# A change to a kernel

A Trainium2 kernel in raw Bass. Each change is traced through the code before it is run; then its result is given, and at the end why.

## The inputs

From the reference program:

~~~python
D_MODEL = 1024
BATCH = 1
SEQ = 512
DEPTH = 1
MEM_LEN = 256
CONV_CH = D_MODEL
CONV_K = 31
DIFF_HEADS = D_MODEL // 128
DIFF_HEAD_DIM = 64
DIFF_V_DIM = 2 * DIFF_HEAD_DIM
DIFF_WIDTH = DIFF_HEADS * DIFF_V_DIM
X_HEADS = 4
X_HEAD_DIM = D_MODEL // X_HEADS
X_WIDTH = X_HEADS * X_HEAD_DIM
N_BRANCH = 3
Q_BLOCK = 128
IN_SIZES = (
    2 * CONV_CH,
    CONV_CH,
    DIFF_WIDTH,
    DIFF_WIDTH,
    DIFF_WIDTH,
    DIFF_WIDTH,
    X_WIDTH,
    X_WIDTH,
    N_BRANCH * D_MODEL,
)
IN_COLS = sum(IN_SIZES)
IN_SPLITS = tuple(int(c) for c in np.cumsum(IN_SIZES)[:-1])
MIX_A = D_MODEL // 2
MIX_B = D_MODEL - MIX_A
CHUNK = 128
A_GROUPS = 4
A_GROUP_DIM = MIX_A // A_GROUPS
B_HEAD_DIM = 64
B_HEADS = MIX_B // B_HEAD_DIM
LORA_W = 64
LORA_A = 64
LORA_G = 160
RWKV_COLS = 3 * MIX_B + LORA_W + LORA_A + LORA_G
IN_COLS_2 = 2 * MIX_A + RWKV_COLS
FFN_HIDDEN = ((8 * D_MODEL + 3 * 256 - 1) // (3 * 256)) * 256
ALPHA = (2 * DEPTH) ** 0.25
LN_EPS = 1e-5
def setup_inputs(seed=0):
    out = dict(first_inputs(seed))
    for name, value in second_inputs(seed + 1).items():
        if name != "x":
            out[name + "_2"] = value
    return out
def setup_inputs(seed=0):
    import zlib
    import numpy as np
    out = dict(_drawn_inputs(seed))
    spreads = {}
    factors = {'mem_norm_g': 8.0,
     'conv_dw_b': 7.106,
     'conv_ln_g': 5.176,
     'conv_ln_b': 31.511,
     'diff_qn_g': 4.538,
     'diff_kn_g': 4.833,
     'lambda_q1': 3.237,
     'lambda_q2': 200.0,
     'diff_subln_g': 4.407,
     'x_qn_g': 8.0,
     'x_kn_g': 8.0,
     'emb_ln_b_2': 2.793,
     'b_ada_2': 4.839,
     'sg_ln_g_2': 29.589,
     'sg_ln_b_2': 64.0,
     'b_s_2': 7.138,
     'w_up_2': 8.0,
     'a0_2': 8.0,
     'a_up_2': 3.065,
     'k_k_2': 182.474,
     'k_a_2': 8.0,
     'r_k_2': 3.428,
     'lnx_g_2': 28.423,
     'lnx_b_2': 64.0,
     'ln1_b_2': 2.82,
     'ln2_b_2': 2.905}
    for name, (base, spread) in spreads.items():
        noise = np.random.default_rng([zlib.crc32(name.encode()), seed]).standard_normal(out[name].shape)
        drawn = base * np.exp(spread * noise) if base else spread * noise
        out[name] = __import__('jax').numpy.asarray(drawn.astype(out[name].dtype))
    for name, factor in factors.items():
        out[name] = (out[name] * factor).astype(out[name].dtype)
    return out
~~~

## The kernel

This version passes the check below. Parts that the changes do not touch are left out, as marked.

~~~python
import itertools
import math
import numpy as np
import concourse.bass as bass
from concourse import mybir
FP32 = mybir.dt.float32
FP32R = mybir.dt.float32r
ACT = mybir.ActivationFunctionType
ALU = mybir.AluOpType
AX = mybir.AxisListType.X
P = 128
D = 1024
# ... lines 13 to 15 left out
TT = S // P
# ... lines 17 to 36 left out
RAW, SPLIT = 4, 3
# ... lines 38 to 45 left out
GAINS_AT = (5, 8, 11, 14)
# ... lines 47 to 52 left out
ROW_SPOT = {"emb": "even", "ln1": "odd", "ln2": "even", "sg": "sg"}
# ... lines 54 to 95 left out
        for half, pair in KEY_PAIRS.get(n, ()):
# ... lines 97 to 99 left out
    for half in range(2):
# ... lines 101 to 125 left out
    for half in range(2):
# ... lines 127 to 132 left out
    for half in range(2):
# ... lines 134 to 151 left out
    def up(self, *key):
        self.count += self.step
        if self.counting:
            assert key not in self.value, key
            self.value[key] = self.count
        assert self.value[key] == self.count, key
        return self.sem, self.step
    def at(self, *key):
        return self.sem, self.value.get(key, 1) if self.counting else self.value[key]
# ... lines 161 to 165 left out
    def up(self):
        self.count += 1
        return self.sem, 1
    def last(self):
        return self.sem, self.count
# ... lines 171 to 200 left out
        self.nc, self.at, self.end = nc, at, end
# ... lines 202 to 218 left out
def build(nc, dram, out):
    plan = unit_plan()
    index = {entry[0]: n for n, entry in enumerate(plan)}
    weights_of = [n for n, entry in enumerate(plan) if entry[2] != "A"]
    by_half = {index[label, n]: (label, n) for n in range(1, FT) for label in ("ffn_g", "ffn_u")}
# ... lines 224 to 229 left out
    by_pool = set(weights_of[SPLIT:turn_of[index["xq", 2]]])
    signals, chains, rings = [], [], []
    def signal(name, step=1):
        signals.append(Signal(nc.alloc_semaphore(name), step))
        return signals[-1]
# ... lines 235 to 247 left out
    for n in range(SPLIT):
        parts[(turn_of[index["ffn_out", 0]] + n) % SPLIT] = usable.pair(f"weight{n}", [P, UNIT])
# ... lines 250 to 313 left out
    x_rows = [second(f"x_rows{t}", [P, D]) for t in range(TT)]
# ... lines 315 to 369 left out
    ln_rows = [here(f"ln_rows{n}", [P, S]) for n in range(2)]
# ... lines 371 to 379 left out
    ln_rows += [here(f"ln_rows{n}", [P, S]) for n in range(2, 4)]
# ... lines 381 to 433 left out
        at = COLUMN_AT[name] + n
# ... lines 435 to 451 left out
    def key_turned_bank(h, c):
        return key_places["xk turned", h][:, cut(c, M)]
    def head_rows(m):
        return slice((m % 2) * HALF, (m % 2 + 1) * HALF)
    def cut(n, size=P):
        return slice(n * size, (n + 1) * size)
    def grid(ap, c=P):
        return ap.rearrange("p (n c) -> p n c", c=c)
    def by_part(ap, part):
        return ap.rearrange("p (n two) c -> p two n c", two=2)[:, part]
    def spread(ap, n):
        return ap.rearrange("p (o c) -> p o c", o=1).broadcast_to([P, n, ap.shape[1]])
    def corner(part):
        return cut(part, CHUNK), cut(part, CHUNK)
    consts = signal("consts_ready")
    pool_own = chain("pool_own")
    act_own = chain("act_own")
    dve_own = chain("dve_own")
    columns_loaded = signal("columns_loaded", 16)
    raw_loaded = [signal(f"raw{n}_loaded", 16) for n in range(RAW)]
    weight_hi, weight_lo, ada_done = signal("weight_hi"), signal("weight_lo"), signal("ada_done")
    weight_lo_pool = signal("weight_lo_pool")
    product = signal("product")
    taken = {"act": signal("taken_act"), "dve": signal("taken_dve")}
    x_loaded = [signal(f"x{t}_loaded", 16) for t in range(TT)]
    mem_loaded = [signal(f"mem{t}_loaded", 16) for t in range(MT)]
    again_loaded = [signal(f"x_again{t}_loaded", 16) for t in range(TT)]
    c_loaded, lam_loaded = signal("c_loaded", 16), signal("lam_loaded", 16)
    ws_loaded, lora_loaded = signal("ws_loaded", 16), signal("lora_loaded", 16)
    rows_loaded = signal("rows_loaded", 16)
    stored, modulated, modulated_odd = signal("out_stored", 16), signal("modulated"), signal("modulated_odd")
    weight_scaled, last_mean = signal("weight_scaled"), signal("last_mean")
    silu_row_ready = signal("silu_row_ready")
    rooted, row_squared = signal("row_rooted"), signal("row_squared")
    turned, turned_hi, turned_lo = signal("turned"), signal("turned_hi"), signal("turned_lo")
    conv_tapped, conv_done = signal("conv_tapped"), signal("conv_done")
    conv_mean, conv_centred = signal("conv_mean"), signal("conv_centred")
    conv_parts, conv_parts_out = signal("conv_parts"), signal("conv_parts_out")
    conv_sq, conv_summed, conv_r = signal("conv_sq"), signal("conv_summed"), signal("conv_r")
    conv_normed, conv_silu, conv_gated = signal("conv_normed"), signal("conv_silu"), signal("conv_gated")
    branch_hi, branch_lo = signal("branch_hi"), signal("branch_lo")
    y_added, y_hi, y_lo = signal("y_added"), signal("y_hi"), signal("y_lo")
    norm_sq, norm_sum, norm_r = signal("norm_sq"), signal("norm_sum"), signal("norm_r")
    squares_added = signal("squares_added")
    norm_hi, norm_lo = signal("norm_hi"), signal("norm_lo")
    key_rooted, key_rows, key_turned = signal("key_rooted"), signal("key_rows"), signal("key_turned")
    v_hi, v_lo = signal("v_hi"), signal("v_lo")
    score, top, tops_ready = signal("score"), signal("top"), signal("tops_ready")
    expd, mixed = signal("expd"), signal("mixed")
    p_turned, p_hi, p_lo = signal("p_turned"), signal("p_hi"), signal("p_lo")
    value, o_sq, o_sum = signal("o_value"), signal("o_sq"), signal("o_sum")
    o_r, o_normed, o_gated = signal("o_r"), signal("o_normed"), signal("o_gated")
    lam_sum, lam_exp, bias_ready = signal("lam_sum"), signal("lam_exp"), signal("bias_ready")
    row_ready, row_stat, row_root = signal("row_ready"), signal("row_stat"), signal("row_root")
    fold_ready = signal("fold_ready")
    masks_ready, wsp_hi, wsp_lo, ws_kept = signal("masks_ready"), signal("wsp_hi"), signal("wsp_lo"), signal("ws_kept")
    sg_gelu, sg_hi, sg_lo = signal("sg_gelu"), signal("sg_hi"), signal("sg_lo")
    sg_mixed, sg_out, ya_hi, ya_lo = signal("sg_mixed"), signal("sg_out"), signal("ya_hi"), signal("ya_lo")
    shift_own, shift_done, lora_ready = signal("rwkv_own_token"), signal("rwkv_shifted"), signal("lora_ready")
    pe_f, act_f, dve_f = signal("feature_pe"), signal("feature_act"), signal("feature_dve")
    pe_c, act_c, dve_c = signal("chunk_pe"), signal("chunk_act"), signal("chunk_dve")
    levels_ready, ident_ready = signal("levels_ready"), signal("ident_ready")
    pe_s, act_s, dve_s = signal("state_pe"), signal("state_act"), signal("state_dve")
    yb_hi, yb_lo = signal("yb_hi"), signal("yb_lo")
    diagonal, gate_sum, gate_row = signal("gate_diagonal"), signal("gate_sum"), signal("gate_row")
    hidden_hi, hidden_lo, hidden_done = signal("ffn_hi"), signal("ffn_lo"), signal("ffn_hidden")
    summed, sum_hi, sum_lo = signal("h3_summed"), signal("h3_sum_hi"), signal("h3_sum_lo")
    weight_summed, part_hi, part_lo = signal("weight_summed"), signal("part_hi"), signal("part_lo")
    part_lo_pool = signal("part_lo_pool")
    used, seven_act, seven_dve = signal("part_used"), signal("seven_act"), signal("seven_dve")
    gate_taken = signal("whole_gate_taken")
    moved = signal("residual_moved")
# ... lines 524 to 530 stand in the diff
        pe.matmul(o, lhs[0], rhs[1], start=False, stop=False, skip_group_check=onto)
        return pe.matmul(o, lhs[1], rhs[0], start=False, stop=stop, skip_group_check=onto)
    def activate(act, o, i, func, bias=0.0, scale=1.0, accum=None):
        if func in (ACT.Exp, ACT.Ln) and table[0] != LN_EXP:
            act.preload_act_table_set(LN_EXP)
            table[0] = LN_EXP
        elif func not in (ACT.Exp, ACT.Ln, ACT.Copy, ACT.Square, ACT.Identity):
            table[0] = func
        if accum is None:
            return act.activation(o, i, func, bias=bias, scale=scale)
        return act.activation(o, i, func, bias=bias, scale=scale, accum_out=accum)
    def exp_table(act):
        act.preload_act_table_set(LN_EXP)
        table[0] = LN_EXP
    def given_back(u):
        label = plan[u][0]
        if label[0] in TILES and label[0] != "ffn_out" and label[-1] == KT // 2 - 1:
            return product.at(*label[:-1], "tile", TILES[label[0]] - 1)
        return product.at(*label)
    def weight_parts(u):
        return early_parts[plan[u][0]] if plan[u][0] in EARLY else parts[turn_of[u] % SPLIT]
    def last_in(slot):
        return half_order[slot - len(half_slots)]
    def feed_hi(act, count=1):
        for _ in range(count):
            n = progress["hi"]
            if n == len(fed):
                return
            progress["hi"] += 1
            u = fed[n]
            act.wait_ge(*(weight_scaled.at(u) if plan[u][0][0] == "ffn_out" else raw_loaded[u % RAW].at(u)))
            if plan[u][0] == EARLY[0]:
                act.wait_ge(*y_lo.at(KT - 1))
            elif plan[u][0] == EARLY[2]:
                act.wait_ge(*yb_lo.at(FW - 1))
            elif plan[u][0][0] == "ffn_out" and plan[u][0][1] < SPLIT:
                act.wait_ge(*used.at(*last_in(2 * plan[u][0][1])))
                act.wait_ge(*used.at(*last_in(2 * plan[u][0][1] + 1)))
            elif plan[u][0] not in EARLY and turn_of[u] >= SPLIT:
                act.wait_ge(*given_back(in_turn[turn_of[u] - SPLIT]))
            act.activation(weight_parts(u)[0][:, :], raw[u % RAW][:, :], ACT.Copy).then_inc(*weight_hi.up(u))
    def lo_ready(u):
        return weight_lo_pool.at(u) if u in by_pool else weight_lo.at(u)
    def split_lo(engine, u, ready):
        hi, lo = weight_parts(u)
        engine.wait_ge(*weight_hi.at(u))
        engine.tensor_tensor(lo[:, :], raw[u % RAW][:, :], view(hi[:, :]), ALU.subtract).then_inc(*ready.up(u))
    def feed_lo(dve, count=1):
        for _ in range(count):
            while progress["lo"] < len(plan):
                u = progress["lo"]
                progress["lo"] += 1
                if u in by_half:
                    continue
                slot = raw[u % RAW][:, :]
                if plan[u][2] == "A":
                    _, v, k = plan[u][0]
                    dve.wait_ge(*raw_loaded[u % RAW].at(u))
                    if v == 0 and k == 0:
                        dve.wait_ge(*silu_row_ready.at())
                    dve.scalar_tensor_tensor(out=slot, in0=slot, scalar=1.0, in1=silu_row[:, :], op0=ALU.mult, op1=ALU.mult,
                                             accum_out=mod[:, v, k:k + 1]).then_inc(*ada_done.up(u))
                    continue
                if u + 1 < len(plan) and plan[u + 1][0][0] == "ffn_out":
                    dve_scale(dve, u + 1)
                if u not in by_pool:
                    split_lo(dve, u, weight_lo)
                break
    def dve_scale(dve, u):
        dve.wait_ge(*raw_loaded[u % RAW].at(u))
        for half in range(2):
# ... lines 602 to 605 left out
    def sync_program(sp):
# ... lines 607 to 623 left out
        for t in range(TT - 1):
            sp.wait_ge(*row_ready.at("ln2", t, 1))
            sp.dma_start(out[cut(t), :], x_rows[t][:, :]).then_inc(*stored.up(t))
        for half in range(2):
            sp.wait_ge(*row_ready.at("ln2", TT - 1, half))
            sp.dma_start(out[cut(TT - 1), cut(half, 512)], x_rows[TT - 1][:, cut(half, 512)]).then_inc(*stored.up(TT - 1, half))
        sp.wait_ge(*stored.at(TT - 1, 1))
    def pool_program(pool):
        pool.memset(ident[:, :], 0.0).then_inc(*pool_own.up())
        pool.memset(ones_all[:, :], 1.0).then_inc(*pool_own.up())
        pool.memset(ones_head[:, :], 0.0).then_inc(*pool_own.up())
        pool.memset(mean_of_32[:, :], 1.0 / 32).then_inc(*pool_own.up())
        pool.memset(EPS6, 1e-6).then_inc(*pool_own.up())
        pool.memset(EPS5, 1e-5).then_inc(*pool_own.up())
        pool.memset(EPSG, 64e-5).then_inc(*pool_own.up())
        pool.memset(SHIFT, 0.5 * LOG2_SHIFT * math.log(2.0)).then_inc(*pool_own.up())
        for n in range(2):
            pool.memset(u_pad[n][:, 0:PAD], 0.0).then_inc(*pool_own.up())
        pool.wait_ge(*pool_own.last())
        pool.memset(ones_head[0:HALF, 0:HALF], 1.0).then_inc(*pool_own.up())
        pool.memset(ones_head[HALF:P, HALF:P], 1.0).then_inc(*pool_own.up())
        pool.wait_ge(*pool_own.last())
# ... lines 646 to 657 left out
        pool.iota(distance[:, :], pattern=[[1, S]], base=-(S - P), channel_multiplier=-1,
                  allow_small_or_imprecise_dtypes=True).then_inc(*pool_own.up())
        pool.wait_ge(*pool_own.last())
        pool.affine_select(out=distance[:, :], in_=distance[:, :], pattern=[[-1, S]], compare_op=ALU.is_ge, fill=MASKED,
                           base=S - P, channel_multiplier=1).then_inc(*pool_own.up())
        pool.wait_ge(*pool_own.last())
# ... lines 664 to 667 left out
                               ALU.mult).then_inc(*bias_ready.up(h))
        pool.wait_ge(*value.at("d", HEADS - 1))
        pool.wait_ge(*ada_done.at(index["ada", 5, KT - 1]))
        for t in range(TT):
            pool.dma_start(x_rows[t][:, :], dram["x"][cut(t), :]).then_inc(*again_loaded[t].up())
        pool.wait_ge(*y_added.at(2, KT - 1))
        pool.dma_start(w_s[:, :], dram["w_s"].rearrange("s g t -> s (g t)")).then_inc(*ws_loaded.up())
        pool.memset(g_up[:, 1, :], 0.0).then_inc(*pool_own.up())
        pool.wait_ge(*pool_own.last())
        pool.dma_start(lora_w[0:HALF, :], dram["w_up"]).then_inc(*lora_loaded.up(0))
        pool.dma_start(lora_w[HALF:P, :], dram["a_up"]).then_inc(*lora_loaded.up(1))
        pool.dma_start(g_up[:, 0, :], dram["g_up"][0:P, :]).then_inc(*lora_loaded.up(2))
        pool.dma_start(g_up[0:32, 1, :], dram["g_up"][P:160, :]).then_inc(*lora_loaded.up(3))
        for half in range(2):
            pool.dma_start(rows[half][:, :], dram["emb_ln_g"][:, cut(half, 512)].broadcast_to([P, 512])).then_inc(
                *rows_loaded.up("emb", half, 0))
            pool.dma_start(rows[2 + half][:, :], dram["emb_ln_b"][:, cut(half, 512)].broadcast_to([P, 512])).then_inc(
                *rows_loaded.up("emb", half, 1))
        pool.memset(keep[:, :], 1.0).then_inc(*pool_own.up())
        pool.memset(wide_mask[:, :, :], 1.0).then_inc(*pool_own.up())
        pool.memset(wide_levels[:, :, :], 1.0).then_inc(*pool_own.up())
        pool.wait_ge(*pool_own.last())
        pool.memset(grid(keep[:, :], CHUNK)[:, :, 0:1], 0.0).then_inc(*pool_own.up())
        for n in range(2):
            pool.affine_select(out=wide_mask[:, n, :], in_=wide_mask[:, n, :], pattern=[[1, P]],
                               compare_op=ALU.is_gt if n == 0 else ALU.is_ge, fill=0.0, base=0,
                               channel_multiplier=-1).then_inc(*pool_own.up())
        for n in range(5):
            size = 2 ** (n + 1)
            pool.affine_select(out=wide_levels[:, n, :], in_=wide_levels[:, n, :], pattern=[[-size, P // size], [0, size]],
                               compare_op=ALU.is_ge, fill=0.0, base=0, channel_multiplier=1).then_inc(*pool_own.up())
            pool.wait_ge(*pool_own.last())
            pool.affine_select(out=wide_levels[:, n, :], in_=wide_levels[:, n, :], pattern=[[size, P // size], [0, size]],
                               compare_op=ALU.is_ge, fill=0.0, base=size - 1, channel_multiplier=-1).then_inc(*pool_own.up())
            pool.wait_ge(*pool_own.last())
        pool.tensor_tensor(wide_levels[:, 5, :], ones_head[:, :], wide_levels[:, 4, :], ALU.subtract).then_inc(*pool_own.up())
        for n in range(4, 0, -1):
            pool.wait_ge(*pool_own.last())
            pool.tensor_tensor(wide_levels[:, n, :], wide_levels[:, n, :], wide_levels[:, n - 1, :], ALU.subtract).then_inc(
                *pool_own.up())
        pool.wait_ge(*pool_own.last())
        for n in range(1, 6):
            pool.tensor_tensor(wide_levels[:, n, :], wide_levels[:, n, :], ident[:, :], ALU.add).then_inc(*levels_ready.up(n))
        pool.wait_ge(*levels_ready.at(5))
        for part in range(2):
            lanes, across = corner(part)
            pool.wait_ge(*pool_own.last())
            for n in range(2):
                pool.tensor_copy(mask[lanes, cut(n, CHUNK)], wide_mask[lanes, n, across]).then_inc(*pool_own.up())
            for n in range(6):
                done = pool.tensor_copy(levels[lanes, n, :], wide_levels[lanes, n, across])
                done.then_inc(*(masks_ready.up() if part == 1 and n == 5 else pool_own.up()))
        pool.wait_ge(*masks_ready.at())
        pool.wait_ge(*ws_loaded.at())
        pool.affine_select(out=w_s[:, :], in_=w_s[:, :], pattern=[[0, 4], [1, P]], compare_op=ALU.is_ge, fill=0.0, base=0,
                           channel_multiplier=-1).then_inc(*ws_kept.up())
        pool.wait_ge(*moved.at("emb", TT - 1, 1))
        for n, name in enumerate(("sg_ln_g", "sg_ln_b", "b_s")):
            pool.dma_start(rows[n][:, :], dram[name].broadcast_to([P, MIX])).then_inc(*rows_loaded.up("sg", n))
        def norm_rows(name):
            for half in range(2):
                pool.dma_start(ln_rows[half][:, :], dram[f"{name}_g"][:, cut(half, 512)].broadcast_to([P, 512])).then_inc(
                    *rows_loaded.up(name, half, 0))
                pool.dma_start(ln_rows[2 + half][:, :], dram[f"{name}_b"][:, cut(half, 512)].broadcast_to([P, 512])).then_inc(
                    *rows_loaded.up(name, half, 1))
        pool.wait_ge(*moved.at("mix", TT - 1, 1))
        norm_rows("ln1")
# ... lines 735 to 740 stand in the diff
    def feature_unit(pe, label, bank, rhs, width=S, mid=None, ready=None, mid_at=KT // 2):
        u = index[label]
        hi, lo = parts[turn_of[u] % SPLIT]
        pe.wait_ge(*lo_ready(u))
        for k in range(KT):
            if ready:
                pe.wait_ge(*ready(k))
            done = mm3(pe, bank[:, 0:width], (hi[:, cut(k)], lo[:, cut(k)]), (rhs[0][:, k, 0:width], rhs[1][:, k, 0:width]),
                       k == 0, k == KT - 1)
            if k == mid_at - 1 and mid:
                mid()
        done.then_inc(*product.up(*label))
    def first_units(pe, what, labels, rhs):
        use = [(unit_bank(pe, label), weight_parts(index[label])) for label in labels]
        for label in labels:
            pe.wait_ge(*lo_ready(index[label]))
        def products(g, features):
            tokens = turned_columns(g)
            for k in features:
                pe.wait_ge(*turned_lo.at(what, g, k))
                for label, (bank, (hi, lo)) in zip(labels, use):
                    done = mm3(pe, bank[:, tokens], (hi[:, cut(k)], lo[:, cut(k)]), (rhs[0][:, k, tokens], rhs[1][:, k, tokens]),
                               k == 0, k == KT - 1)
                    if g and k == KT - 1:
                        done.then_inc(*product.up(*label))
        products(0, range(KT // 2))
        pe_turn_group(pe, what, x_rows, 1)
        products(0, range(KT // 2, KT))
        products(1, range(KT))
    def token_unit(pe, label, pair, out_banks, lhs, bank_of):
        for _ in token_steps(pe, label, pair, out_banks, lhs, bank_of):
            pass
    def token_steps(pe, label, pair, out_banks, lhs, bank_of):
        u = index[(*label, pair)]
        hi, lo = parts[turn_of[u] % SPLIT]
        tiles, last = TILES[label[0]], pair == KT // 2 - 1
        pe.wait_ge(*lo_ready(u))
        for t in range(tiles):
            if pair == 0:
                out_banks.append(bank_of(t))
            for j in range(2):
                k = 2 * pair + j
                done = mm3(pe, out_banks[t], (lhs[0][:, k, cut(t)], lhs[1][:, k, cut(t)]),
                           (hi[:, cut(j, 512)], lo[:, cut(j, 512)]), k == 0, k == KT - 1)
            if last:
                done.then_inc(*product.up(*label, "tile", t))
            elif t == tiles - 1:
                done.then_inc(*product.up(*label, pair))
            yield
    def token_rows(pe, label, out_banks, lhs, turn):
        last = KT // 2 - 1
        for t in range(TT):
            for pair in range(1, last + 1):
                if t == 0:
                    pe.wait_ge(*lo_ready(index[(*label, pair)]))
                hi, lo = parts[turn_of[index[(*label, pair)]] % SPLIT]
                for j in range(2):
                    k = 2 * pair + j
                    done = mm3(pe, out_banks[t], (lhs[0][:, k, cut(t)], lhs[1][:, k, cut(t)]),
                               (hi[:, cut(j, 512)], lo[:, cut(j, 512)]), False, k == KT - 1)
                if pair == last:
                    done.then_inc(*product.up(*label, "tile", t))
                elif t == TT - 1:
                    done.then_inc(*product.up(*label, pair))
            if t == 2:
                turn()
    def unit_bank(pe, label):
        return units.take(pe, label, taken[TAKEN_BY[label[0]]], *label)
    def turn_places(what):
# ... lines 810 to 829 left out
    def pe_first_unit(pe, label):
        bank, (hi, lo) = unit_bank(pe, label), parts[turn_of[index[label]]]
        def products(g, k):
            tokens = turned_columns(g)
            pe.wait_ge(*turned_lo.at("x", g, k))
            return mm3(pe, bank[:, tokens], (hi[:, cut(k)], lo[:, cut(k)]), (h_T[0][:, k, tokens], h_T[1][:, k, tokens]),
                       k == 0, k == KT - 1)
        for pair in range(KT // 2):
            pe_turn_pair(pe, "x", x_in, 1, pair)
            if pair == 0:
                pe.wait_ge(*lo_ready(index[label]))
# ... lines 841 to 898 left out
        for half, pair in KEY_PAIRS.get(n, ()):
# ... lines 900 to 911 left out
        for half in range(2):
# ... lines 913 to 1092 left out
    def pe_first_out(pe):
        for half in range(2):
# ... lines 1095 to 1100 left out
        token_rows(pe, ("w_out", 1), out_banks, h_T, lambda: pe_turn_group(pe, "emb", x_rows, 0))
# ... lines 1102 to 1321 left out
    def head_steps(head, i, steps=HEAD_STEPS):
        for _ in range(steps.get(i, 0)):
# ... lines 1324 to 1337 left out
        for half in range(2):
# ... lines 1339 to 1342 left out
    def pe_out_steps(pe):
        pe.wait_ge(*ya_lo.at(TT - 1))
        for pair in range(KT // 2 - 1):
            if pair == 2:
                pe.wait_ge(*yb_lo.at(1))
            yield from token_steps(pe, ("w_out_2", 0), pair, first_out, (Mix(0), Mix(1)),
                                   lambda t: side.take(pe, ("w_out_2", 0, t), moved, "mix", t, 0))
    def pe_second_out(pe):
# ... lines 1351 to 1353 left out
        token_unit(pe, ("w_out_2", 1), 0, out_banks, (Mix(0), Mix(1)),
                   lambda t: half_places.take(pe, ("w_out_2", 1, t), moved, "mix", t, 1))
        token_rows(pe, ("w_out_2", 1), out_banks, (Mix(0), Mix(1)), lambda: pe_turn_group(pe, "ln1", x_rows, 0))
    def half_of(n, part):
        return half_slots[half_turn[n, part] % len(half_slots)]
    def pe_whole(pe, n):
        for label in ("ffn_g", "ffn_u"):
            bank = whole_places[label].take(pe, n, *((gate_taken, n) if label == "ffn_g" else (hidden_done, n)))
            for half in range(2):
                part = label[-1] + str(half)
                hi, lo = half_of(n, part)
                pe.wait_ge(*part_ready(n, part))
                for j in range(KT // 2):
                    k = half * (KT // 2) + j
                    done = mm3(pe, bank, (hi[:, cut(j)], lo[:, cut(j)]), (h3_T[0][:, k, :], h3_T[1][:, k, :]), k == 0, k == KT - 1)
                done.then_inc(*used.up(n, part))
    def pe_sevens(pe, n):
# ... lines 1371 to 1376 left out
        def product_of(part, bank, start=True):
            hi, lo = half_of(n, part)
# ... lines 1379 to 1381 left out
            for k in range(KT // 2):
                done = mm3(pe, bank[:, 0:M], (hi[:, cut(k)], lo[:, cut(k)]), moving(part, k), start and k == 0,
# ... lines 1384 to 1396 left out
    def pe_ffn(pe):
        first_units(pe, "ln1", EARLY[2:4], h3_T)
# ... lines 1399 to 1406 left out
        def last_product(t, half, n):
            hi, lo = parts[turn_of[index["ffn_out", n]] % SPLIT]
            return mm3(pe, out_banks[t, half], (hidden_hi_of[n][:, cut(t)], hidden_rest[n][:, cut(t)]),
                       (hi[:, cut(half, 512)], lo[:, cut(half, 512)]), False, n == FT - 1)
        for n in range(FT - SPLIT):
            u = index["ffn_out", n]
            hi, lo = parts[turn_of[u] % SPLIT]
            pe.wait_ge(*lo_ready(u))
            pe.wait_ge(*hidden_lo.at(n))
            for t in range(TT):
                for half in range(2):
                    if n == 0:
                        out_banks[t, half] = last_places.take(pe, ("ffn", t, half), row_ready, "x3", t, half)
                    done = mm3(pe, out_banks[t, half], (hidden_hi_of[n][:, cut(t)], hidden_rest[n][:, cut(t)]),
                               (hi[:, cut(half, 512)], lo[:, cut(half, 512)]), n == 0, False)
            done.then_inc(*product.up("ffn_out", n))
        for n in range(FT - SPLIT, FT):
            pe.wait_ge(*lo_ready(index["ffn_out", n]))
# ... lines 1425 to 1445 left out
    def act_turned(act, what, hi, gain, g, k):
        act.wait_ge(*turned.at(what, g, turned_last(what, k)))
        activate(act, hi[:, k, turned_columns(g)], turned_bank(what, g, k), ACT.Copy, scale=column(gain, k)).then_inc(
# ... lines 1449 to 1527 left out
    def act_keys(act):
# ... lines 1529 to 1579 left out
        for n in range(KT):
# ... lines 1581 to 1583 left out
            if n in (0, 1, 3, 5):
                act_x_gate(act, (0, 1, 3, 5).index(n))
# ... lines 1586 to 1796 left out
    def act_modulated(act, what, hi, n, g, features):
        def rounded(k):
            act.wait_ge(*modulated.at(what, g, k))
            act.activation(hi[:, k, turned_columns(g)], modulated_full(what, g, k), ACT.Copy).then_inc(*turned_hi.up(what, g, k))
        for k in features:
            gain, shift = fold[:, 2 * n, k:k + 1], fold[:, 2 * n + 1, k:k + 1]
            if k % 2 and what == "ln1":
                activate(act, hi[:, k, turned_columns(g)], turned_bank(what, g, k), ACT.Identity, bias=shift, scale=gain).then_inc(
# ... lines 1805 to 1816 left out
    def act_rows(act, what, hi, n):
        for t in range(TT):
            act_row_root(act, what, t, EPS5)
            if t == 2:
                act_modulated(act, what, hi, n, 0, range(6))
# ... lines 1822 to 1825 left out
        act_modulated(act, what, hi, n, 0, range(6, KT))
        act_modulated(act, what, hi, n, 1, range(KT))
# ... lines 1828 to 1969 left out
        for half in range(2):
# ... lines 1971 to 1985 left out
    def part_source(n, part):
        if part in weight_sums:
            return weight_sums[part][:, :]
        label, half = {"B11": ("ffn_g", 0), "B21": ("ffn_g", 1), "B22": ("ffn_u", 1)}.get(part, ("ffn_" + part[0], int(part[1] == "1")))
        return raw[index[label, n] % RAW][:, cut(half, S)]
    def part_ready(n, part):
        return part_lo_pool.at(n, part) if n in SEVENS and part in POOL_PARTS else part_lo.at(n, part)
    def rest_of_part(engine, n, part, ready):
        hi, lo = half_of(n, part)
        engine.wait_ge(*part_hi.at(n, part))
        engine.tensor_tensor(lo, part_source(n, part), view(hi), ALU.subtract).then_inc(*ready.up(n, part))
    def act_part(act, n, part):
        i = half_order.index((n, part))
        if part in weight_sums:
            act.wait_ge(*weight_summed.at(n, part))
        else:
            u = index["ffn_u" if part in ("B22", "u0", "u1") else "ffn_g", n]
# ... lines 2003 to 2022 left out
    def act_sevens(act, n):
        gate = act_ring.take(act, ("ffn", n), hidden_done, n)
        act.wait_ge(*used.at(n, "B11"))
        if n > SEVENS[0]:
            act.wait_ge(*seven_dve.at(SEVENS[SEVENS.index(n) - 1], "U2"))
# ... lines 2028 to 2051 left out
    def act_ffn(act):
        act_rows(act, "ln1", h3_T[0], 1)
# ... lines 2054 to 2070 left out
        for t in range(TT):
            mean, square = last_spots(t)
            act.wait_ge(*last_mean.at(t))
            activate(act, last_squares[:, :], x_rows[t][:, :], ACT.Square, bias=mean, accum=square).then_inc(*act_own.up())
# ... lines 2075 to 2080 left out
    def dve_rest(dve, o, full, hi, step):
        dve.wait_ge(*step)
        return dve.tensor_tensor(o, full, view(hi), ALU.subtract)
# ... lines 2084 to 2138 left out
    def dve_taps(dve, n):
# ... lines 2140 to 2147 left out
        for j in range(1, CONV_K):
# ... lines 2149 to 2161 left out
            if (n, j) in MEMORY_LO:
                pair = MEMORY_LO.index((n, j))
# ... lines 2164 to 2444 left out
    def dve_fold(dve):
        dve.wait_ge(*ada_done.at(index["ada", 5, KT - 1]))
# ... lines 2447 to 2460 left out
    def dve_first_out(dve):
        dve_y_lo(dve, KT - 1)
        dve_fold(dve)
        def residual(t, half):
# ... lines 2465 to 2468 left out
            rows_half = x_rows[t][:, cut(half, 512)]
            dve.tensor_tensor(rows_half, rows_half, bank, ALU.add).then_inc(*row_ready.up("x1", t, half))
# ... lines 2471 to 2476 left out
    def dve_modulated(dve, what, pair, g, k):
        full = modulated_full(what, g, k)
        if what == "ln1" and k % 2 == 0:
# ... lines 2480 to 2483 left out
        if what == "ln1" and k % 2:
# ... lines 2485 to 2487 left out
    def dve_rows(dve, what, pair, residual):
        for t in range(TT):
            dve.wait_ge(*row_ready.at({"emb": "x1", "ln1": "x2"}[what], t, 0))
            dve_piece_stat(dve, what, t, x_rows[t], 2, 0)
            dve.wait_ge(*residual(t))
            dve_row_stat(dve, what, t, x_rows[t], 2, done=1)
            dve_row_norm(dve, what, t, x_rows[t][:, :], row_ready.up(what, t))
# ... lines 2495 to 2499 left out
        for k in range(KT):
            dve_modulated(dve, what, pair, 1, k)
            if what == "ln1" and k % 2:
# ... lines 2503 to 2505 left out
    def dve_gain_rows(dve, what, t, half, gains):
        rows_half = x_rows[t][:, cut(half, 512)]
        mult(dve, rows_half, rows_half, gains[half][:, :]).then_inc(*dve_own.up())
        dve.wait_ge(*dve_own.last())
        return dve.tensor_tensor(rows_half, rows_half, gains[2 + half][:, :], ALU.add)
    def dve_second_in(dve):
        dve_rest(dve, w_sp[1][:, :], w_s[:, :], w_sp[0][:, :], wsp_hi.at()).then_inc(*wsp_lo.up())
        dve.wait_ge(*rows_loaded.at("emb", 1, 1))
        for n in range(4):
            if n >= 2:
                feed_lo(dve)
            for half in range(2):
                dve_gain_rows(dve, "emb", n, half, rows).then_inc(*moved.up("emb", n, half))
# ... lines 2519 to 2538 left out
    def dve_spatial(dve, t):
# ... lines 2540 to 2543 left out
        if t == 0:
            dve.wait_ge(*rows_loaded.at("sg", 2))
# ... lines 2546 to 2561 left out
        dve.tensor_tensor(f_logw[:, :], f_total[:, :], f_logw[:, :], ALU.subtract).then_inc(*dve_f.up(f, "before"))
# ... lines 2563 to 2681 left out
        dve_rest(dve, y_b[:, f, 1, :], y0, y_b[:, f, 0, :], yb_hi.at(f)).then_inc(*yb_lo.up(f))
        yield
    def dve_rwkv(dve):
        rwkv_rounds(lambda f: dve_features(dve, f), lambda f: dve_tokens(dve, f), lambda f: dve_chunks(dve, f),
                    lambda f: dve_states(dve, f), lambda: dve_out_steps(dve), lambda v: None)
    def dve_diagonals(dve, v):
        for half in range(2):
            for n in range(4):
                k = 4 * half + n
                done = dve.tensor_scalar(gate_tiles[v][half][:, cut(n)], ident[:, :], mod[:, v, k:k + 1], None, ALU.mult)
                if n == 3:
                    done.then_inc(*diagonal.up(v, half))
    def dve_residual(dve, what, t, half, bank, gate, o):
        mult(dve, o, bank, gate[:, :]).then_inc(*moved.up(what, t, half))
        dve.wait_ge(*moved.at(what, t, half))
        rows_half = x_rows[t][:, cut(half, 512)]
        return fused(dve, rows_half, rows_half, ALPHA, o, ALU.mult, ALU.add)
    def dve_out_steps(dve):
        dve_diagonals(dve, 2)
        for n in range(3 * TT + 1):
            if n in OUT_FEEDS:
                feed_lo(dve)
            yield
    def dve_second_out(dve):
        def residual(t, half):
            dve.wait_ge(*gate_row.at(2, half))
            dve.wait_ge(*product.at("w_out_2", half, "tile", t))
            bank = side["w_out_2", 0, t] if half == 0 else half_places["w_out_2", 1, t]
            o = product_ring.take(dve, ("mix", t, half), row_ready, "x2", t, half)
            dve_residual(dve, "mix", t, half, bank, gate_tiles[2][half], o).then_inc(*row_ready.up("x2", t, half))
            return row_ready.at("x2", t, half)
        feed_lo(dve, 4 - len(OUT_FEEDS))
        for t in range(TT):
            residual(t, 0)
        feed_lo(dve, KT // 2 - SPLIT + 2)
        dve_rows(dve, "ln1", h3_T, lambda t: residual(t, 1))
    def dve_full_sum(dve, name):
        a11, a12, a21, a22 = (h3_full[:, cut(k, KT // 2), cut(g, M)] for g in range(2) for k in range(2))
        s1, s2, s3, s4 = (full_sums[f"S{n}"][:, :, :] for n in range(1, 5))
        o, a, b, op = {"S1": (s1, a21, a22, ALU.add), "S2": (s2, s1, a11, ALU.subtract), "S3": (s3, a11, a21, ALU.subtract),
                       "S4": (s4, a12, s2, ALU.subtract)}[name]
        if name == "S1":
            dve.wait_ge(*modulated.at("ln1", 1, KT - 2))
            dve.wait_ge(*modulated_odd.at(1, KT - 1))
        elif name == "S2":
            dve.wait_ge(*summed.at("S1"))
        elif name == "S4":
            dve.wait_ge(*summed.at("S2"))
            dve.wait_ge(*sum_lo.at("S1"))
        dve.tensor_tensor(o, a, b, op).then_inc(*summed.up(name))
    def dve_sum(dve, name):
        dve_rest(dve, sums[name][1][:, :, :], full_sums[name][:, :, :], sums[name][0][:, :, :], sum_hi.at(name)).then_inc(*sum_lo.up(name))
    def dve_parts(dve, n, first, last):
        if n < FT:
            for part in parts_of(n)[first:last]:
                if n not in SEVENS or part not in POOL_PARTS:
                    rest_of_part(dve, n, part, part_lo)
    def dve_weight_sum(dve, n, name):
        if n not in SEVENS:
            return
        b11, b21, b12, b22 = (raw[index[label, n] % RAW][:, cut(half, S)] for label in ("ffn_g", "ffn_u") for half in range(2))
        a, b = {"T1": (b12, b11), "T3": (b22, b12), "T2": (b22, weight_sums["T1"][:, :]), "T4": (b21, weight_sums["T2"][:, :])}[name]
        for label in ("ffn_g", "ffn_u"):
            u = index[label, n]
            dve.wait_ge(*raw_loaded[u % RAW].at(u))
        if name in ("T2", "T4"):
            dve.wait_ge(*weight_summed.at(n, "T1" if name == "T2" else "T2"))
# ... lines 2749 to 2760 stand in the diff
        dve_parts(dve, n + 1, 0, 1)
        dve_weight_sum(dve, n + 1, "T2")
        dve_weight_sum(dve, n + 1, "T4")
        dve_parts(dve, n + 1, 1, 6)
        if n == FT - 1:
            dve_out_ahead(dve, 0, 2)
            dve_out_ahead(dve, 2, AHEAD - 1)
        dve.wait_ge(*gate_taken.at(n))
        dve.wait_ge(*used.at(n, "u1"))
        mult(dve, hidden[n][:, :], whole_places["ffn_u"][n], act_ring["ffn", n]).then_inc(*hidden_done.up(n))
        dve_parts(dve, n + 1, 6, 7)
        if n == FT - 1:
            dve_out_ahead(dve, AHEAD - 1, AHEAD)
    def dve_sevens(dve, n):
        up = up_tiles[n % 2]
        def added(name, o, a, part):
            bank = seven_places["T1" if part == "B22" else part][n]
            dve.wait_ge(*used.at(n, part))
            dve.tensor_tensor(o, a, bank[:, 0:M], ALU.add).then_inc(*seven_dve.up(n, name))
        dve_weight_sum(dve, n + 1, "T1")
        dve_weight_sum(dve, n + 1, "T3")
        dve_weight_sum(dve, n + 1, "T2")
        dve_parts(dve, n + 1, 0, 1)
        dve.wait_ge(*seven_act.at(n, "first"))
        added("U2", second_sum, first_copy, "T2")
        dve_weight_sum(dve, n + 1, "T4")
        dve_parts(dve, n + 1, 1, 2)
        dve.wait_ge(*seven_dve.at(n, "U2"))
        added("U3", third_sum, second_sum, "T3")
        dve_parts(dve, n + 1, 2, 3)
        if n == FT - 1:
# ... lines 2792 to 2799 stand in the diff
        added("C21", gate_half, third_sum, "T4")
        dve_parts(dve, n + 1, 4, 6)
        if n == FT - 1:
            dve_out_ahead(dve, 2, AHEAD - 1)
        if n == GATES_AT:
            dve_diagonals(dve, 5)
        added("C12", up[:, firsts], second_sum, "B22")
        dve.wait_ge(*seven_act.at(n, "C11"))
        dve.wait_ge(*seven_act.at(n, "C21"))
        dve.wait_ge(*seven_dve.at(n, "C12"))
        mult(dve, hidden[n][:, :], up[:, :], act_ring["ffn", n]).then_inc(*hidden_done.up(n))
        dve_parts(dve, n + 1, 6, 7)
        if n == FT - 1:
            dve_out_ahead(dve, AHEAD - 1, AHEAD)
    def dve_out_ahead(dve, first, last):
        feed_lo(dve)
        for n in range(first, last):
            dve_hidden_lo(dve, n)
    def dve_ffn(dve):
        for name in ("S1", "S2", "S3"):
            dve_full_sum(dve, name)
        dve_sum(dve, "S1")
        dve_sum(dve, "S2")
        dve.wait_ge(*taken["act"].at("ffn_g", 0))
        dve.wait_ge(*product.at("ffn_u", 0))
        mult(dve, hidden[0][:, :], units["ffn_u", 0], act_ring["ffn", 0]).then_inc(*taken["dve"].up("ffn_u", 0))
# ... lines 2826 to 2832 stand in the diff
            if n in SEVENS:
                dve_sevens(dve, n)
            else:
                dve_whole(dve, n)
        for n in range(AHEAD, FT):
# ... lines 2838 to 2843 stand in the diff
                dve_last_residual(dve, t, half)
                if t and half == 0:
                    dve_last_rows(dve, t - 1)
            dve_last_centred(dve, t)
        dve_last_rows(dve, TT - 1)
    def dve_hidden_lo(dve, n):
        dve_rest(dve, hidden_rest[n][:, :], hidden[n][:, :], hidden_hi_of[n][:, :], hidden_hi.at(n)).then_inc(*hidden_lo.up(n))
    def dve_last_residual(dve, t, half):
        rows_half, sums = x_rows[t][:, cut(half, 512)], spot(ROW_SPOT["ln2"], t, "stats", n=12)
        dve.wait_ge(*product.at("ffn_out", FT - 1, "tile", t, half))
        dve.scalar_tensor_tensor(out=rows_half, in0=rows_half, scalar=ALPHA, in1=last_places["ffn", t, half], op0=ALU.mult, op1=ALU.add,
                                 accum_out=sums[:, half:half + 1]).then_inc(*row_ready.up("x3", t, half))
    def dve_last_centred(dve, t):
        sums, (mean, _) = spot(ROW_SPOT["ln2"], t, "stats", n=12), last_spots(t)
        dve.wait_ge(*row_ready.at("x3", t, 1))
        dve.tensor_scalar(mean, sums[:, 0:1], sums[:, 1:2], -1.0 / D, ALU.add, ALU.mult).then_inc(*last_mean.up(t))
        dve.wait_ge(*last_mean.at(t))
        for half in range(2):
            o = final_ring.take(dve, ("ffn", t, half), row_ready, "ln2", t, half)
            fused(dve, o, x_rows[t][:, cut(half, 512)], mean, ln_rows[half][:, :], ALU.add, ALU.mult).then_inc(*moved.up("ffn", t, half))
    def dve_last_rows(dve, t):
        dve.wait_ge(*row_root.at("ln2", t))
        for half in range(2):
            dve.wait_ge(*moved.at("ffn", t, half))
            fused(dve, x_rows[t][:, cut(half, 512)], final_ring["ffn", t, half], spot(ROW_SPOT["ln2"], t, "r"), ln_rows[2 + half][:, :],
                  ALU.mult, ALU.add).then_inc(*row_ready.up("ln2", t, half))
    programs = {"sync": sync_program, "scalar": act_program, "vector": dve_program, "gpsimd": pool_program,
                "tensor": pe_program}
    start_pass()
    for program in programs.values():
        program(Count())
    for again in (*signals, *chains, *rings):
        again.again()
    start_pass()
    with nc.Block() as block:
        @block.sync
        def _(sp):
            sync_program(sp)
        @block.scalar
        def _(act):
            act_program(act)
        @block.vector
        def _(dve):
            dve_program(dve)
        @block.gpsimd
        def _(pool):
            pool_program(pool)
        @block.tensor
        def _(pe):
            pe_program(pe)
def pack_weights(inputs):
    plan = unit_plan()
    packed = np.zeros((len(plan), P, UNIT), np.float32)
    for n, (_, array, kind, row, col) in enumerate(plan):
        w = np.asarray(inputs[array])[0]
        if kind == "F":
            part = w[:, col:col + P].reshape(KT, P, -1).transpose(1, 0, 2)
            packed[n].reshape(P, KT, P)[:, :, 0:part.shape[2]] = part
        elif kind == "T":
            packed[n] = w[row:row + 256, col:col + 512].reshape(2, P, 512).transpose(1, 0, 2).reshape(P, UNIT)
        elif kind == "A":
            packed[n] = w[:, col:col + P].T
        else:
            packed[n] = w[row:row + P, :]
    return packed
def pack_columns(inputs):
    packed = np.zeros((N_COLUMNS, P), np.float32)
    for name, size in COLUMN_VECTORS:
# ... lines 2912 to 2914 left out
        at = COLUMN_AT[name]
# ... lines 2916 to 2943 left out
~~~

## The check

Each version is built for the chip and then run in the instruction-level simulator with its race detector on. The run must end, and the outputs must be finite and agree with the reference within bounds. A version can fail by a data race, a semaphore race, a deadlock, NaN or inf, wrong values, a read of memory that it has not written, or a refusal by the build. The simulator fills memory that was never written with NaN and refuses most reads of bytes that still belong to an earlier tile.

## Change 1, to the kernel above

~~~diff
--- before.py
+++ after.py
@@ -524,7 +524,7 @@
     progress = {}
     table = [None]
     def start_pass():
-        progress.update(hi=0, lo=0, gains=0)
+        progress.update(hi=0, lo=0)
         table[0] = None
     def mm3(pe, o, lhs, rhs, start, stop, onto=False):
         pe.matmul(o, lhs[0], rhs[0], start=start, stop=False, skip_group_check=onto)
@@ -735,6 +735,14 @@
         for n in SEVENS:
             for part in POOL_PARTS:
                 rest_of_part(pool, n, part, part_lo_pool)
+            if n in GAINS_AT:
+                pool.wait_ge(*rows_loaded.at("ln1", 1, 1))
+                t = GAINS_AT.index(n)
+                for half in range(2):
+                    rows_half = x_rows[t][:, cut(half, 512)]
+                    pool.tensor_tensor(rows_half, rows_half, ln_rows[half][:, :], ALU.mult).then_inc(*pool_own.up())
+                    pool.wait_ge(*pool_own.last())
+                    pool.tensor_tensor(rows_half, rows_half, ln_rows[2 + half][:, :], ALU.add).then_inc(*moved.up("ln1", t, half))
             if n == LAST_ROWS_AT:
                 pool.wait_ge(*moved.at("ln1", TT - 1, 1))
                 norm_rows("ln2")
@@ -2749,12 +2757,6 @@
         if n > SEVENS[0]:
             dve.wait_ge(*part_lo.at(SEVENS[SEVENS.index(n) - 1], name))
         dve.tensor_tensor(weight_sums[name][:, :], a, b, ALU.subtract).then_inc(*weight_summed.up(n, name))
-    def dve_gains(dve):
-        for _ in range(2):
-            if progress["gains"] < 2 * TT:
-                t, half = divmod(progress["gains"], 2)
-                progress["gains"] += 1
-                dve_gain_rows(dve, "ln1", t, half, ln_rows).then_inc(*moved.up("ln1", t, half))
     def dve_whole(dve, n):
         dve_weight_sum(dve, n + 1, "T1")
         dve_weight_sum(dve, n + 1, "T3")
@@ -2792,8 +2794,6 @@
             dve_out_ahead(dve, 0, 2)
         dve.wait_ge(*seven_dve.at(n, "U3"))
         added("C22", up[:, lasts], third_sum, "T1")
-        if n in GAINS_AT:
-            dve_gains(dve)
         dve_parts(dve, n + 1, 3, 4)
         if n > SEVENS[0]:
             dve.wait_ge(*seven_act.at(SEVENS[SEVENS.index(n) - 1], "C21"))
@@ -2826,7 +2826,6 @@
         dve_sum(dve, "S3")
         dve_full_sum(dve, "S4")
         dve_sum(dve, "S4")
-        dve.wait_ge(*rows_loaded.at("ln1", 1, 1))
         for n in range(1, FT):
             if n == FT - 1:
                 dve_scale(dve, index["ffn_out", 0])
@@ -2838,6 +2837,7 @@
             feed_lo(dve)
             dve_hidden_lo(dve, n)
         feed_lo(dve, FT)
+        dve.wait_ge(*moved.at("ln1", TT - 1, 1))
         dve.wait_ge(*rows_loaded.at("ln2", 1, 1))
         for t in range(TT):
             for half in range(2):
~~~

### Trace

1. The diff, hunk by hunk.
   - `start_pass`: the `gains=0` entry of `progress` is dropped.
   - Pool program: inside `for n in SEVENS`, at `n in GAINS_AT` = (5, 8, 11, 14), Pool multiplies and adds on `x_rows[t]` halves of 512 columns. It reads `ln_rows[0..3]`, increments `pool_own` and then `moved` under `("ln1", t, half)`.
   - `dve_gains` is removed.
   - `dve_sevens`: its call at `GAINS_AT` is removed.
   - `dve_ffn`: the wait on `rows_loaded.at("ln1", 1, 1)` is removed.
   - `dve_ffn`, near its end: a wait on `moved.at("ln1", TT - 1, 1)` is added ahead of the wait for the ln2 rows.

2. Leftover names. With `dve_gains` gone, does anything printed still read `progress["gains"]`? The only printed readers were in the removed function. `dve_gain_rows` stays, since `dve_second_in` calls it with `"emb"`. The name check closes there.

3. Coverage of rows. `GAINS_AT.index(n)` gives t = 0 for n = 5, t = 1 for n = 8, t = 2 for n = 11 and t = 3 for n = 14. With halves 0 and 1 that makes eight increments of `moved`, keys `("ln1", 0, 0)` to `("ln1", 3, 1)`. TT is 4 for SEQ 512, so every row tile is covered once. The old code took two entries of `progress["gains"]` per visit, the same eight in the same order.

4. Legality of the new operands. `x_rows` is loaded by DMA and `ln_rows` comes from `here(...)` and is loaded by `pool.dma_start`, so both are SBUF. The Trainium skill's GPSIMD page bars only PSUM to this engine and lists elementwise `tensor_tensor` as slower but possible. Shapes are [128, 512] on both sides. Arithmetic is x*g then +b, as in `dve_gain_rows`.

5. Order between the two new Pool instructions. The add reads what the multiply wrote. The GPSIMD page warns that consecutive Pool instructions are no barrier between cores. Here `pool.wait_ge(*pool_own.last())` stands between them, and `last()` returns the current count, which includes that multiply. It closes.

6. Order of `ln_rows` before the reads. `norm_rows("ln1")` issues four DMAs, and its last key is `("ln1", 1, 1)`. Pool waits on that key before the multiply. Because `rows_loaded` is one semaphore shared by several DMAs, the DMA page's warning about early engine completions applies, but the ending value is the total of all issued through that point; the ln2 loads are issued later, at `LAST_ROWS_AT`, after these have been waited for. At n = 5 the total is exact, so all four have landed.

7. Order of `x_rows` against earlier users. Does Pool overwrite a row that PE still transposes for ln1? Before the gain at n = 5, `rest_of_part` has waited on `part_hi.at(5, part)`, which the Scalar engine raises from its FFN program. `act_ffn` begins with `act_rows(act, "ln1", ...)`, whose `act_modulated` reads all the turned banks of both groups. The exact waits are in left-out lines, so this ordering is likely rather than fully displayed. It is not needed for the finding below.

8. Now the semaphore `moved`. It is `signal("residual_moved")`: one `Signal`, one semaphore, step 1. `up` does `self.count += self.step` and, in the counting pass, stores `self.value[key] = self.count`. `at` later returns that stored number. A key's number is therefore its position in the order in which the Python programs run.

9. That order is given by `programs = {"sync": ..., "scalar": ..., "vector": dve_program, "gpsimd": pool_program, "tensor": ...}` and `for program in programs.values(): program(Count())`. The whole vector program is counted before the first Pool line. Does the Pool increment then get a number that matches its place at run time?

10. The printed ups on `moved`, before the change, are all on the Vector engine:
   - `moved.up("emb", n, half)`: 8, values 1 to 8.
   - `moved.up(what, t, half)` with `"mix"`: 8, values 9 to 16.
   - `moved.up("ln1", t, half)`: 8, values 17 to 24.
   - `moved.up("ffn", t, half)` in `dve_last_centred`: 8, values 25 to 32.
   One engine's order matched both numbering and running.

11. After the change the vector pass numbers emb 1 to 8, mix 9 to 16 and ffn 17 to 24. Then the Pool pass numbers ln1 25 to 32. So `moved.at("ln1", 3, 1)` is 32. The assertion in `up` does not object: the second pass issues blocks in the order scalar, vector, gpsimd, tensor, so the counts repeat. The build has no printed objection to this numbering.

12. Running it. When Vector comes to the new line `dve.wait_ge(*moved.at("ln1", TT - 1, 1))`, it has made emb and mix: 16. Pool can add at most its eight ln1 increments: 24. The wait asks for 32. The missing eight are the `"ffn"` increments, which are made in `dve_last_centred`, called in the `for t in range(TT)` loop after that wait on the same engine. The Vector engine waits for its own later work. Any increments in left-out vector lines raise both totals alike and do not supply the eight.

13. The other waiter. At `n == LAST_ROWS_AT` Pool does `pool.wait_ge(*moved.at("ln1", TT - 1, 1))`, also 32. Even with all its eight gains behind it, the semaphore is at 24. `norm_rows("ln2")` comes only after this wait, so the ln2 loads never start. If further `SEVENS` remain after that n, their `part_lo_pool` increments are missing too, and PE stalls earlier still. The value of `LAST_ROWS_AT` is left out, but either case ends blocked.

14. Could a semaphore race be met first? Waits on the emb and mix numbers stay at or below 16. Pool's first ln1 increment follows its own `pool.wait_ge(*moved.at("mix", TT - 1, 1))`, value 16, so it cannot satisfy an emb or mix wait early. The ffn numbers 17 to 24 could be met by Pool's increments, in `dve_last_rows` for instance, but those waits stand behind the blocked one on Vector. No earlier printed wait is met wrongly.

15. Could wrong values or NaN come first? Every output row is stored after `row_ready.at("ln2", ...)`, raised only in `dve_last_rows`, behind the same block. No output is written.

16. Ranking. The certain fault on every schedule is the count: `moved` was a one-engine counter, and a second engine now takes numbers after the ffn ones while its work is needed before them. Both Pool and Vector wait for 32 with 24 reachable. The ordering of `x_rows` in step 7 is only a lesser possibility. The forecast is a run that never ends.

Verdict before the run: it deadlocks (chance of passing: 3 in 100).

### Result

The version deadlocked.

~~~text
DeadlockException: Deadlock detected!
simulate(): machine quiescent with 29 timeline(s) still parked — deadlock:
  core 0 I-17365: parked on SemWait { wait: SyncWait { sync_type: semaphore, id: 230, ant_name: Some("part_lo_pool"), wait_mode: sem_ge_imm, wait_value: Some(46), wait_reg: None }, receive_overhead_ns: 29 }
  core 0 I-3416: parked on SemWait { wait: SyncWait { sync_type: semaphore, id: 231, ant_name: Some("part_used"), wait_mode: sem_ge_imm, wait_value: Some(110), wait_reg: None }, receive_overhead_ns: 4 }
  core 0 I-7193: parked on SemWait { wait: SyncWait { sync_type: semaphore, id: 232, ant_name: Some("seven_act"), wait_mode: sem_ge_imm, wait_value: Some(46), wait_reg: None }, receive_overhead_ns: 11 }
  core 0 I-7979: parked on SemWait { wait: SyncWait { sync_type: semaphore, id: 235, ant_name: Some("residual_moved"), wait_mode: sem_ge_imm, wait_value: Some(32), wait_reg: None }, receive_overhead_ns: 8 }
  core 0 I-851: parked on 
~~~

## Trying a fix

Steps 11 to 13 found it: I-7979 parks on `residual_moved` for 32, with 24 reachable, because Pool's `moved.up("ln1", t, half)` is numbered after "ffn". The `part_lo_pool` wait for 46 likely follows. The message is cut. Pool's gains need a separate count.

~~~diff
--- before.py
+++ after.py
@@ -522,4 +522,5 @@
     gate_taken = signal("whole_gate_taken")
     moved = signal("residual_moved")
+    rows_gained = signal("ln1_rows_gained")
     progress = {}
     table = [None]
@@ -743,7 +744,7 @@
                     pool.tensor_tensor(rows_half, rows_half, ln_rows[half][:, :], ALU.mult).then_inc(*pool_own.up())
                     pool.wait_ge(*pool_own.last())
-                    pool.tensor_tensor(rows_half, rows_half, ln_rows[2 + half][:, :], ALU.add).then_inc(*moved.up("ln1", t, half))
+                    pool.tensor_tensor(rows_half, rows_half, ln_rows[2 + half][:, :], ALU.add).then_inc(*rows_gained.up(t, half))
             if n == LAST_ROWS_AT:
-                pool.wait_ge(*moved.at("ln1", TT - 1, 1))
+                pool.wait_ge(*rows_gained.at(TT - 1, 1))
                 norm_rows("ln2")
     def feature_unit(pe, label, bank, rhs, width=S, mid=None, ready=None, mid_at=KT // 2):
@@ -2838,5 +2839,5 @@
             dve_hidden_lo(dve, n)
         feed_lo(dve, FT)
-        dve.wait_ge(*moved.at("ln1", TT - 1, 1))
+        dve.wait_ge(*rows_gained.at(TT - 1, 1))
         dve.wait_ge(*rows_loaded.at("ln2", 1, 1))
         for t in range(TT):
~~~

Pool alone raises `rows_gained`, so both waits ask for 8, all from earlier Pool work, and `moved` is Vector's again with "ffn" at 17 to 24. Risks: one more semaphore, a left-out wait that still names "ln1" on `moved`, a `LAST_ROWS_AT` below 14, and a hidden race on `x_rows`. The Scalar waits behind `part_hi` likely order the transposes first, so a pass is likely. Chance of passing: 86 in 100.

The patched version passed the check.

The run confirms that a count raised by Pool alone ends the deadlock, with finite outputs within bounds and no race reported; the patched version was not run on a chip. It cures the fault and keeps the gains on Pool. It gives up no part of the change and costs one more semaphore. The printed lines show no other signal whose numbering the change upset. The transposes placed behind `part_hi` remain a guess at left-out lines.

## Why change 1 failed

The rule is the code's own: a number from `at` means only "this many increments", so it fits one order of increments. `up` hands the numbers out in the order of `programs`, "vector" before "gpsimd", whatever the order at run time.

In the kernel before the change, all printed increments of `moved` were Vector's, so numbering and execution agreed. A chip would hang as well, by the code's counts.

The trace in hindsight. The forecast was right and so was the cause. Steps 8 to 13 decided it.

Step 16, "Both Pool and Vector wait for 32", is likely false. The printed part of the list has one wait on `residual_moved`; the wait on `seven_act` at 46 is likely Vector's, inside `dve_sevens`, ahead of its new wait. The list is cut off. Vector's new wait could not be met either, but it was likely not where that engine parked.

Step 13 had the chain that the message bears out: the increments of `part_lo_pool` stop when Pool blocks.

Step 7 rested on left-out lines. The patched version keeps the same `x_rows` accesses, and the race detector raised nothing on it.

To carry over. When increments of a counted semaphore move to another engine, recompute the number of every key in the order in which the programs are counted, and check that each wait's number can be reached without the increments that stand behind that wait, and cannot be reached before the increment that its key names.
